# A change to a kernel

A Trainium2 kernel in raw Bass. Each change is traced through the code before it is run; then its result is given, and at the end why.

## The inputs

From the reference program:

~~~python
D_MODEL = 1024
BATCH = 1
SEQ = 256
DEPTH = 2
CONV_CH = D_MODEL // 2
CONV_WIDTH = 31
NSA_HEADS = 8
NSA_KV_HEADS = 2
HEAD_DIM = (D_MODEL // 2) // NSA_HEADS
CMP_BLOCK = 32
CMP_STRIDE = 16
CMP_HIDDEN = 256
SEL_BLOCK = 64
SEL_TOP_N = 16
WINDOW = 512
Q_BLOCK = 128
FORCE_SCORE = 1e4
SHORT_CONV_WIDTH = 3
MEM_LEN = 256
XA_HEADS = 4
XA_HEAD_DIM = D_MODEL // XA_HEADS
N_GROUPS = 4
EXPERTS_PER_GROUP = 8
N_EXPERTS = N_GROUPS * EXPERTS_PER_GROUP
EXPERT_HIDDEN = D_MODEL // 2
EXPERT_TOP_K = 2
DISPATCH_ROWS = 256
DN_ALPHA = (2 * DEPTH) ** 0.25
DN_BETA = (8 * DEPTH) ** -0.25
LN_EPS = 1e-5
NEG_INF = -1e30
KV_COLS = NSA_KV_HEADS * HEAD_DIM
EVEN_SPLIT_SIZES = (CONV_CH, CONV_CH, NSA_HEADS * HEAD_DIM, KV_COLS, KV_COLS, KV_COLS, KV_COLS, KV_COLS, KV_COLS, 3 * NSA_HEADS)
EVEN_IN_COLS = sum(EVEN_SPLIT_SIZES)
kernel_name = 'hybrid_conformer_nsa_shortconv_hmoe'
~~~

The reference program's inputs, by name, type and shape:

~~~text
x: float32 [1, 256, 1024]
mem: float32 [1, 256, 1024]
mem_wk: float32 [1024, 1024]
mem_wv: float32 [1024, 1024]
ev_w_in: float32 [1, 1024, 2328]
ev_conv_w: float32 [1, 31, 512]
ev_conv_b: float32 [1, 512]
ev_cnorm_g: float32 [1, 512]
ev_cnorm_b: float32 [1, 512]
ev_cmp_pe_k: float32 [1, 32, 64]
ev_cmp_w1_k: float32 [1, 2048, 256]
ev_cmp_w2_k: float32 [1, 256, 64]
ev_cmp_pe_v: float32 [1, 32, 64]
ev_cmp_w1_v: float32 [1, 2048, 256]
ev_cmp_w2_v: float32 [1, 256, 64]
ev_w_out: float32 [1, 1024, 1024]
od_w_in: float32 [1, 1024, 3072]
od_conv_w: float32 [1, 3, 1024]
od_w_out: float32 [1, 1024, 1024]
ln_mix_g: float32 [2, 1024]
ln_mix_b: float32 [2, 1024]
xa_wq: float32 [2, 1024, 1024]
xa_wo: float32 [2, 1024, 1024]
ln_xa_g: float32 [2, 1024]
ln_xa_b: float32 [2, 1024]
moe_wg: float32 [2, 1024, 4]
moe_bg: float32 [2, 4]
moe_we: float32 [2, 1024, 4, 8]
moe_be: float32 [2, 4, 8]
moe_w1: float32 [2, 32, 1024, 512]
moe_w3: float32 [2, 32, 1024, 512]
moe_w2: float32 [2, 32, 512, 1024]
ln_ffn_g: float32 [2, 1024]
ln_ffn_b: float32 [2, 1024]
~~~

## The kernel

This version passes the check below. Parts that the changes do not touch are left out, as marked.

~~~python
from contextlib import ExitStack
import concourse.bass as bass
from concourse import mybir
F32 = mybir.dt.float32
BF16 = mybir.dt.bfloat16
U32 = mybir.dt.uint32
I32 = mybir.dt.int32
ACT = mybir.ActivationFunctionType
ALU = mybir.AluOpType
AX = mybir.AxisListType.X
P = 128
D = 1024
S = 256
TT = S // P
KC = D // P
DEPTH = 2
# ... lines 17 to 21 left out
HD = (D // 2) // HEADS
CMP_STRIDE = 16
NCMP = (S - 32) // CMP_STRIDE + 1
XH = 4
# ... lines 26 to 35 stand in the diff
GELU_A = 0.044715
GELU_B = 0.7978845608028654
LN_COUNT = 3 * DEPTH
C_CB, C_CG, C_CN, C_OD, C_PK, C_PV, C_ALL = 0, 4, 8, 12, 36, 52, 68
class Steps:
    def __init__(self, eng, sem):
        self.eng, self.sem, self.n = eng, sem, 0
    def mark(self, ins):
        ins.then_inc(self.sem, 1)
        self.n += 1
        return self.n
    def wait(self, n=None):
        self.eng.wait_ge(self.sem, self.n if n is None else n)
    def do(self, ins):
        self.mark(ins)
        self.wait()
def program(nc, T, out):
    ctx = ExitStack()
    with ctx:
        def sb(name, shape, dt=F32):
            return ctx.enter_context(nc.sbuf_tensor(name, shape, dt))
        def sem(name):
            return ctx.enter_context(nc.semaphore(name))
        ring = sb("ring", [P, RING, 4096])
# ... lines 60 to 64 left out
        mem_kT = sb("mem_kT", [P, KC, S])
        mem_v = sb("mem_v", [P, TT, D])
        gb = sb("gb", [P, 2, D])
# ... lines 68 to 74 stand in the diff
        probT = sb("probT", [P, 2, 2, TT, S])
        z = prob[:, 0:1, :, :].rearrange("p o a (b s) -> p (o a) b s", b=2)
        ghid, gtmp = probT[0:64, 0, 0, 0, :], probT[0:64, 0, 0, 1, :]
# ... lines 78 to 86 left out
        ident = sb("ident", [P, P])
# ... lines 88 to 95 left out
        zero16 = sb("zero16", [P, 512], BF16)
        half = sb("half", [P, TT])
        iota = sb("iota", [P, CAP])
        eps = sb("eps", [P, 1])
        round_caps = sb("round_caps", [P, ROUNDS - 1])
# ... lines 101 to 112 left out
        ohg = sb("ohg", [P, TT, NG])
        esel = sb("esel", [P, TT, 8])
        etmp = sb("etmp", [P, TT, NG, EPG])
# ... lines 116 to 126 stand in the diff
            for names, sizes in shapes:
                n = 1
                for x_ in sizes:
                    n *= x_
                v_ = flat[:, at:at + n]
                at += n
                if len(sizes) > 1:
# ... lines 134 to 148 stand in the diff
        mv = sb("mv", [P, TT, 2])
        rstd = sb("rstd", [P, TT, 1])
        esum = sb("esum", [P, TT, NG])
        vare = sb("vare", [P, TT, 1])
        banks = [ctx.enter_context(nc.psum_tensor(f"bank{i}", [P, 512], F32)) for i in range(8)]
        loaded = [sem(f"loaded{i}") for i in range(RING)]
# ... lines 155 to 197 left out
        rounds_ready = sem("rounds_ready")
        held_over = sem("held_over")
        shift_done = [sem(f"shift_done{L}") for L in range(DEPTH)]
        class Family:
            def __init__(self, name):
                self.w1_used = sem(f"{name}_w1_used")
                self.hid_done = sem(f"{name}_hid_done")
# ... lines 205 to 211 stand in the diff
                self.y_done = sem(f"{name}_y_done")
                self.y_ready = sem(f"{name}_y_ready")
                self.scattered = sem(f"{name}_scattered")
                self.disp_built = sem(f"{name}_disp_built")
                self.disp_gated = sem(f"{name}_disp_gated")
                self.gather_done = sem(f"{name}_gather_done")
                self.gathered = sem(f"{name}_gathered")
        main = Family("first")
        over = [Family(f"more{L}") for L in range(DEPTH)]
        slot_of, slot_uses, slot_last = {}, [0] * RING, [None] * RING
        order = []
        bank_of, fills, rotation = {}, [0] * 8, [0]
        moe_base = []
        def slot(key):
            return ring[:, slot_of[key][0], :]
        def wait_loaded(eng, key):
            s, n = slot_of[key]
            eng.wait_ge(loaded[s], 16 * n)
        def claim(pe, key, bank=None):
            b = rotation[0] if bank is None else bank
            if bank is None:
                rotation[0] = (b + 1) % 8
            if fills[b]:
                pe.wait_ge(bank_drained[b], fills[b])
            fills[b] += 1
            bank_of[key] = (b, fills[b])
            return banks[b]
        def filled(ins, key):
            ins.then_inc(bank_filled[bank_of[key][0]], 1)
        def wait_filled(eng, key):
            b, n = bank_of[key]
            eng.wait_ge(bank_filled[b], n)
            return banks[b]
        def drained(ins, key):
            ins.then_inc(bank_drained[bank_of[key][0]], 1)
# ... lines 247 to 256 stand in the diff
        def _(sp):
            at = [0]
            def load(key, dst_view, src):
                s = at[0] % RING
                at[0] += 1
                last = slot_last[s]
                if last is not None:
                    sp.wait_ge(last[0], last[1])
# ... lines 265 to 268 left out
                sp.dma_start(dst_view(ring[:, s, :]), src).then_inc(loaded[s], 16)
# ... lines 270 to 275 left out
            sp.dma_start(x[:, :, :], T["x"][0].rearrange("(t p) d -> p t d", p=P)).then_inc(x_loaded, 16)
            load_cols("av", T["ev_w_in"][0], 0)
            load_cols("ag", T["ev_w_in"][0], 512)
            sp.dma_start(rows1[0:TAPS * CC, :], T["ev_conv_w"][0].rearrange("j (c p) -> (j c) p", p=P)).then_inc(rows_loaded, 16)
            for c, n in ((C_CB, "ev_conv_b"), (C_CG, "ev_cnorm_g"), (C_CN, "ev_cnorm_b")):
                sp.dma_start(rows2[c:c + CC, :], T[n][0].rearrange("(c p) -> c p", p=P)).then_inc(rows_loaded, 16)
            sp.dma_start(rows2[C_OD:C_OD + 24, :], T["od_conv_w"][0].rearrange("j (c p) -> (j c) p", p=P)).then_inc(rows_loaded, 16)
            for c, n in ((C_PK, "ev_cmp_pe_k"), (C_PV, "ev_cmp_pe_v")):
                sp.dma_start(rows2[c:c + 16, :], T[n][0].rearrange("(j l) d -> j (l d)", l=2)).then_inc(rows_loaded, 16)
            sp.dma_start(gb[:, :, :], T["mem"][0].rearrange("(t p) d -> p t d", p=P)).then_inc(mem_loaded, 16)
# ... lines 286 to 289 left out
            load_cols("mk1", T["mem_wk"], 512)
            for b, n in enumerate(("ev_cmp_w1_k", "ev_cmp_w1_v")):
                load(f"c{b}", lambda r: r.rearrange("p (j n) -> p j n", j=16),
                     T[n][0].rearrange("(j p) n -> p j n", p=P))
            load_cols("mv0", T["mem_wv"], 0)
# ... lines 295 to 301 stand in the diff
                    load_out("wo_mix0a", T["ev_w_out"][0], 0)
                    load_out("wo_mix0b", T["ev_w_out"][0], 512)
                else:
                    for h in range(2):
                        for part, c0 in (("c", D), ("h", 2 * D), ("b", 0)):
# ... lines 307 to 309 left out
                for h in range(2):
                    load_cols(f"xq{L}{h}", T["xa_wq"][L], 512 * h)
                for h in range(2):
                    load_out(f"xo{L}{'ab'[h]}", T["xa_wo"][L], 512 * h)
# ... lines 314 to 338 stand in the diff
                sp.dma_start(out[0, t * P:(t + 1) * P, :], x[:, t, :]).then_inc(stored, 16)
            sp.wait_ge(stored, 16 * TT)
        @block.tensor
        def _(pe):
            mm = nc.tensor.matmul
# ... lines 344 to 351 left out
            def transposed(key, src):
                for t in range(TT):
                    for h in range(2):
                        ps = claim(pe, (key, t, h))
                        if key[0] == "n" and h == 0:
                            if t == 1 or key[1] % 3 == 2:
                                keep_warm(ps, (20, 10)[t])
                            pe.wait_ge(n_ready, 2 * key[1] + t + 1)
# ... lines 360 to 577 left out
            for L in range(DEPTH):
# ... lines 579 to 652 left out
                for t in range(TT):
                    for h in range(2):
                        wait_drained(pe, (("n", 3 * L + 1), t, h))
                    for k in range(KC):
# ... lines 657 to 666 stand in the diff
                ps = claim(pe, ("pos", L))
                keep_warm(ps, 15)
                pe.wait_ge(mask_ready, L + 1)
                mm(ps[:, 0:NE], tri[:, :], mask[:, 0, :], start=True, stop=True)
                mm(ps[:, NE:2 * NE], tri[:, :], mask[:, 1, :], start=True, stop=False)
                mm(ps[:, NE:2 * NE], ones[:, :], mask[:, 0, :], start=False, stop=True)
                mm(ps[:, 64:64 + NE], ones[:, :], mask[:, 0, :], start=True, stop=False)
                filled(mm(ps[:, 64:64 + NE], ones[:, :], mask[:, 1, :], start=False, stop=True), ("pos", L))
                pe.wait_ge(bank_drained[7], fills[7])
                keep_warm(banks[7], 6)
# ... lines 677 to 785 stand in the diff
            eng.wait_ge(gb_loaded, 32 * (i + 1))
            if i < LN_COUNT - 1:
                for h in range(2):
                    wait_filled(eng, (("n", i), t, h))
            else:
                eng.wait_ge(n_ready, 2 * i + t + 1)
            st.do(ops.tensor_tensor(x[:, t, :], x[:, t, :], gb[:, 0, :], ALU.mult))
            ops.tensor_tensor(x[:, t, :], x[:, t, :], gb[:, 1, :], ALU.add).then_inc(x_ready[t], 1)
        def norm_dve(st, v, i):
            if i == 0:
                v.wait_ge(small_loaded, 16 * 12)
            def stats(t):
# ... lines 798 to 809 stand in the diff
                v.wait_ge(ln_rstd, 2 * i + t + 1)
                nc.vector.tensor_scalar(x[:, t, :], x[:, t, :], mv[:, t, 0:1], rstd[:, t, :], ALU.subtract, ALU.mult).then_inc(n_ready, 1)
            def to_xT(t):
# ... lines 813 to 818 left out
                drained(nc.vector.tensor_tensor(o, o, lngT[:, i, 1, 4:8].unsqueeze(2).to_broadcast([P, 4, P]), ALU.add), (("n", i), t, 1))
# ... lines 820 to 832 left out
        def norm_act(a, i):
            for t in range(TT):
                ps = wait_filled(a, (("n", i), t, 0))
                for k in range(4):
                    ins = nc.scalar.activation(xT[:, k, t * P:(t + 1) * P], ps[:, k * P:(k + 1) * P], ACT.Identity,
                                               scale=lngT[:, i, 0, k:k + 1], bias=lngT[:, i, 1, k:k + 1])
                drained(ins, (("n", i), t, 0))
        @block.vector
        def _(v):
            st = Steps(v, dve_step)
            tt, ts, stt, cp = nc.vector.tensor_tensor, nc.vector.tensor_scalar, nc.vector.scalar_tensor_tensor, nc.vector.tensor_copy
            nc.vector.memset(zero16[:, :], 0.0).then_inc(zero_ready, 1)
# ... lines 845 to 852 stand in the diff
                for h in range(2):
                    if h:
                        ps = wait_filled(v, (("x",), t, h))
                        drained(cp(xT[:, 4 * h:4 * h + 4, t * P:(t + 1) * P], ps[:, :].rearrange("p (k s) -> p k s", k=4)), (("x",), t, h))
            ps = wait_filled(v, ("cols",))
            ts(cw[:, 0:TAPS * CC], ps[:, 0:TAPS * CC], 0.5, None, ALU.mult)
            drained(cp(cols[:, :], ps[:, P:P + C_ALL]), ("cols",))
            wait_drained(v, ("cols",))
            for c in range(CC):
                v.wait_ge(sig_ready, c + 1)
                ps = banks[bank_of[("a", c)][0]]
                drained(stt(out=aT[:, c, PAD:PAD + S], in0=scr[:, c % 2, :], scalar=1.0, in1=ps[:, 0:S], op0=ALU.add, op1=ALU.mult), ("a", c))
            for t in range(TT):
                ps = wait_filled(v, (("mem",), t, 1))
                drained(cp(memT[:, 4:8, t * P:(t + 1) * P], ps[:, :].rearrange("p (k s) -> p k s", k=4)), (("mem",), t, 1))
# ... lines 868 to 877 left out
            for k in range(TAPS):
                for c in range(CC):
                    w = cw[:, k * CC + c:k * CC + c + 1]
                    src = aT[:, c, k:k + S]
# ... lines 882 to 989 left out
            for L in range(DEPTH):
# ... lines 991 to 1054 left out
                tt(rs[:, 2, :], top[:, :, 1, 1], top[:, :, 1, 0], ALU.subtract).then_inc(eexp_in, 1)
# ... lines 1056 to 1062 left out
                for t in range(TT):
                    ins = tt(mk[:, t, :, :], ohg[:, t, :].unsqueeze(2).to_broadcast([P, NG, EPG]),
                             esel[:, t, :].unsqueeze(1).to_broadcast([P, NG, EPG]), ALU.mult)
# ... lines 1066 to 1093 stand in the diff
                st.do(tt(rs[:, 4, :], rs[:, 4, :], rs[:, 1, :], ALU.mult))
                st.do(nc.vector.reciprocal(rs[:, 4, :], rs[:, 4, :]))
                st.do(tt(rs[:, 5, :], rs[:, 4, :], rs[:, 3, :], ALU.mult))
# ... lines 1097 to 1099 left out
                v.wait_ge(mask_ready, L + 1)
                st.do(tt(esel[:, :, :], e01[:, 0, :, :], e01[:, 1, :, :], ALU.add))
                for t in range(TT):
# ... lines 1103 to 1165 stand in the diff
            st = Steps(a, act_step)
            act, cp = nc.scalar.activation, nc.scalar.copy
            for t in range(TT):
                ps = wait_filled(a, (("x",), t, 0))
                drained(cp(xT[:, 0:4, t * P:(t + 1) * P], ps[:, :].rearrange("p (k s) -> p k s", k=4)), (("x",), t, 0))
            for c in range(CC):
# ... lines 1172 to 1174 left out
                act(scr[:, c % 2, :], ps[:, S:2 * S], ACT.Tanh, scale=0.5).then_inc(sig_ready, 1)
            for t in range(TT):
                ps = wait_filled(a, (("mem",), t, 0))
                drained(cp(memT[:, 0:4, t * P:(t + 1) * P], ps[:, :].rearrange("p (k s) -> p k s", k=4)), (("mem",), t, 0))
            a.wait_ge(consts_ready, 2)
            cp(causal16[:, :], causal[:, :])
            cp(ident16[:, :], ident[:, :]).then_inc(masks16_ready, 1)
            for j in range(2):
                ps = wait_filled(a, ("q", j))
                drained(nc.scalar.mul(qT[:, 2 * j:2 * j + 2, :], ps[:, :].rearrange("p (c s) -> p c s", c=2), HD ** -0.5), ("q", j))
# ... lines 1185 to 1252 left out
            for L in range(DEPTH):
# ... lines 1254 to 1265 left out
                def xexps(h):
# ... lines 1267 to 1272 left out
                    drained(act(prob[:, h % 2, 1, 0:S], ps[:, S:2 * S], ACT.Exp, bias=stat[:, o + 1:o + 2], accum_out=stat[:, o + 3:o + 4]), ("xs", L, h))
                def evac_xo(h):
                    ps = wait_filled(a, ("xo", L, h))
                    drained(cp(oT[:, 2 * h:2 * h + 2, :], ps[:, :].rearrange("p (c s) -> p c s", c=2)), ("xo", L, h))
# ... lines 1277 to 1285 left out
                for t in range(TT):
                    ins = act(esum[:, t, :], g8[:, t, 0:NG], ACT.Exp, bias=rs[:, 0, t:t + 1], accum_out=rs[:, 1, t:t + 1])
                    if t == 0:
                        st.mark(ins)
                ins.then_inc(gexp, 1)
# ... lines 1291 to 1321 stand in the diff
        def _(g):
            st = Steps(g, pool_step)
            ms, sel = nc.gpsimd.memset, nc.gpsimd.affine_select
            st.do(ms(ident[:, :], 0.0))
# ... lines 1326 to 1328 left out
            def small(dst, src):
                g.dma_start(dst, src).then_inc(small_loaded, 16)
# ... lines 1331 to 1335 left out
            for m in range(2):
                for s, n in enumerate(("ln_mix", "ln_xa", "ln_ffn")):
                    dst = lngT[:, :, m, :].rearrange("p (l s) k -> p s l k", s=3)[:, s, :, :]
                    g.dma_start(dst, T[f"{n}_{'gb'[m]}"].rearrange("l (p k) -> p l k", k=KC)).then_inc(small_loaded, 16)
            g.dma_start(rbias[:, :, 0:NG], T["moe_bg"].unsqueeze(0).to_broadcast([P, DEPTH, NG])).then_inc(bias_loaded, 16)
            g.dma_start(rbias[:, :, NG:NG + NE], T["moe_be"].rearrange("l g e -> l (g e)").unsqueeze(0).to_broadcast([P, DEPTH, NE])).then_inc(bias_loaded, 16)
# ... lines 1342 to 1393 left out
~~~

## The check

Each version is built for the chip and then run in the instruction-level simulator with its race detector on. The run must end, and the outputs must be finite and agree with the reference within bounds. A version can fail by a data race, a semaphore race, a deadlock, NaN or inf, wrong values, a read of memory that it has not written, or a refusal by the build. The simulator fills memory that was never written with NaN and refuses most reads of bytes that still belong to an earlier tile.

## Change 1, to the kernel above

~~~diff
--- before.py
+++ after.py
@@ -26,10 +26,12 @@
 NG = 4
 EPG = 8
 NE = NG * EPG
-CAP = 64
-PAIRS = NE // 2
+CAP = 32
+Q = 4
 ROUNDS = S // CAP
 RING = 6
+SETS = RING // 3
+TURNS = NE // SETS
 ALPHA = (2 * DEPTH) ** 0.25
 EPS = 1e-5
 NEG = -1e30
@@ -68,7 +70,7 @@
         qT = sb("qT", [P, CC, S])
         aT = sb("aT", [P, CC, PAD + S])
         kT = sb("kT", [P, 2, 2 * S])
-        xgT = kT[:, :, :].rearrange("p a b -> p (a b)").rearrange("p (k s) -> p k s", k=KC)
+        xgT = kT[:, :, :].rearrange("p a b -> p (a b)")[:, 0:KC * CAP].rearrange("p (k s) -> p k s", k=KC)
         blocks = sb("blocks", [P, 2, 16, 2, 16])
         v_sb = sb("v_sb", [P, TT, 2, P])
         prob = sb("prob", [P, 2, 2, 2 * S])
@@ -116,11 +118,11 @@
         e01 = sb("e01", [P, 2, TT, EPG])
         rs = sb("rs", [P, 8, TT])
         mask = sb("mask", [P, TT, NE])
-        place = sb("place", [P, TT, NE + 2])
-        gate = sb("gate", [P, TT, NE + 2])
-        counts = sb("counts", [P, 4, PAIRS])
-        rounds = sb("rounds", [P, PAIRS, 2], I32)
-        shifted = sb("shifted", [P, TT, 2])
+        place = sb("place", [P, TT, NE])
+        gate = sb("gate", [P, TT, NE])
+        counts = sb("counts", [P, 4, NE])
+        rounds = sb("rounds", [P, NE, 2], I32)
+        shifted = sb("shifted", [P, TT, 1])
         def carve(t, shapes):
             flat = t[:].rearrange({3: "p a b -> p (a b)", 4: "p a b c -> p (a b c)", 5: "p a b c d -> p (a b c d)"}[len(t.shape)])
             at, found = 0, []
@@ -134,15 +136,15 @@
                     v_ = v_.rearrange(f"p ({names}) -> p {names}", **dict(zip(names.split(), sizes)))
                 found.append(v_)
             return found
-        hid, hidT, th, u512 = carve(probT, [("n", (512,)), ("c s", (4, P)), ("n", (512,)), ("n", (512,))])
+        hid, hidT, th, glu = carve(probT, [("n", (P,)), ("c s", (4, CAP)), ("n", (P,)), ("n", (P,))])
         y, comb, disp, dispg = carve(prob, [
-            ("n", (D,)),
+            ("n", (D // Q,)),
             ("n", (S,)),
-            ("t e s", (TT, 2, CAP)),
-            ("t e s", (TT, 2, CAP))])
-        more_disp, more_dispg = carve(blocks, [("t e s", (TT, 2, CAP)), ("t e s", (TT, 2, CAP))])
-        (more_xgT,) = carve(qT, [("k s", (KC, P))])
-        (more_y,) = carve(aT, [("n", (D,))])
+            ("t s", (TT, CAP)),
+            ("t q s", (TT, Q, CAP))])
+        more_disp, more_dispg = carve(blocks, [("t s", (TT, CAP)), ("t q s", (TT, Q, CAP))])
+        (more_xgT,) = carve(qT, [("k s", (KC, CAP))])
+        (more_y,) = carve(aT, [("n", (D // Q,))])
         more_comb = scr[:, 0, :]
         u = sb("u", [P, S])
         bn = sb("bn", [P, TT, 2, 6])
@@ -205,7 +207,6 @@
                 self.tanh_done = sem(f"{name}_tanh_done")
                 self.glu_done = sem(f"{name}_glu_done")
                 self.hidden_ready = sem(f"{name}_hidden_ready")
-                self.hidT_done = sem(f"{name}_hidT_done")
                 self.hidT_ready = sem(f"{name}_hidT_ready")
                 self.comb_done = sem(f"{name}_comb_done")
                 self.comb_ready = sem(f"{name}_comb_ready")
@@ -247,10 +248,10 @@
         def wait_drained(eng, key):
             b, n = bank_of[key]
             eng.wait_ge(bank_drained[b], n)
-        def load_rounds(eng, pair):
-            at_ = rounds[0:1, bass.ds(pair, 1), :] if not isinstance(pair, int) else rounds[0:1, pair:pair + 1, :]
+        def load_rounds(eng, e):
+            at_ = rounds[0:1, bass.ds(e, 1), :] if not isinstance(e, int) else rounds[0:1, e:e + 1, :]
             n = eng.value_load(at_[:, 0, 0:1], min_val=0, max_val=ROUNDS - 1)
-            before = eng.value_load(at_[:, 0, 1:2], min_val=0, max_val=8)
+            before = eng.value_load(at_[:, 0, 1:2], min_val=0, max_val=TT * S // CAP)
             return n, before
         block = ctx.enter_context(nc.Block())
         @block.sync
@@ -295,7 +296,7 @@
             load_cols("mv1", T["mem_wv"], 512)
             PARTS = (("moe_w1", "w1_used"), ("moe_w3", "hid_done"), ("moe_w2", "y_done"))
             def expert_weights(name, L, i, j):
-                w = T[name][L].rearrange("(i j) a b -> i j a b", j=2)[i, j]
+                w = T[name][L].rearrange("(i j) a b -> i j a b", j=SETS)[i, j]
                 return w.rearrange("(p k) n -> p (k n)", p=P)
             for L in range(DEPTH):
                 if L == 0:
@@ -314,25 +315,27 @@
                 for s in range(RING):
                     if slot_last[s] is not None:
                         sp.wait_ge(slot_last[s][0], slot_last[s][1])
-                    sp.dma_start(ring[:, s, :], expert_weights(PARTS[s // 2][0], L, 0, s % 2)).then_inc(loaded[s], 16)
+                    sp.dma_start(ring[:, s, :], expert_weights(PARTS[s % 3][0], L, 0, s // 3)).then_inc(loaded[s], 16)
                 moe_base.append(list(slot_uses))
                 sp.wait_ge(rounds_ready, L + 1)
-                with sp.Fori(1, PAIRS) as i:
-                    n, before = load_rounds(sp, i - 1)
-                    for s in range(RING):
-                        if s % 2 == 0:
+                e0 = L * NE
+                with sp.Fori(1, TURNS) as i:
+                    for j in range(SETS):
+                        n, before = load_rounds(sp, i * SETS + (j - SETS))
+                        for m in range(3):
                             with sp.If(n > 0):
-                                sp.wait_ge((over[L].w1_used, over[L].hid_done, over[L].y_done)[s // 2], before + n)
+                                sp.wait_ge((over[L].w1_used, over[L].hid_done, over[L].y_done)[m], before + n)
                                 sp.sem_inc(held_over, 1)
-                            sp.wait_ge((main.w1_used, main.hid_done, main.y_done)[s // 2], i + L * PAIRS)
-                        sp.dma_start(ring[:, s, :], expert_weights(PARTS[s // 2][0], L, i, s % 2)).then_inc(loaded[s], 16)
-                n, before = load_rounds(sp, PAIRS - 1)
-                with sp.If(n > 0):
-                    sp.wait_ge(over[L].scattered, before + n)
-                    sp.sem_inc(held_over, 1)
+                            sp.wait_ge((main.w1_used, main.hid_done, main.y_done)[m], i * SETS + (e0 + j - SETS + 1))
+                            sp.dma_start(ring[:, 3 * j + m, :], expert_weights(PARTS[m][0], L, i, j)).then_inc(loaded[3 * j + m], 16)
+                for j in range(SETS):
+                    n, before = load_rounds(sp, NE - SETS + j)
+                    with sp.If(n > 0):
+                        sp.wait_ge(over[L].scattered, before + n)
+                        sp.sem_inc(held_over, 1)
                 for s in range(RING):
-                    slot_uses[s] += PAIRS
-                    slot_last[s] = ((main.w1_used, main.hid_done, main.y_done)[s // 2], (L + 1) * PAIRS)
+                    slot_uses[s] += TURNS
+                    slot_last[s] = ((main.w1_used, main.hid_done, main.y_done)[s % 3], e0 + NE - SETS + s // 3 + 1)
                 at[0] = 0
             for t in reversed(range(TT)):
                 sp.wait_ge(x_ready[t], LN_COUNT)
@@ -657,10 +660,7 @@
                         ins = mm(ps[:, t * 64:t * 64 + NG + NE], xT[:, k, t * P:(t + 1) * P], wr[:, L, k, :],
                                  start=(k == 0), stop=(k == KC - 1))
                 filled(ins, ("lg", L))
-                acc = []
-                for t in range(TT):
-                    for h in range(2):
-                        acc.append(claim(pe, ("f", 3 * L + 2, t, h), bank=2 * t + h))
+                acc = [claim(pe, ("f", 3 * L + 2, q), bank=q) for q in range(Q)]
                 for a in acc:
                     mm(a[:, :], zero16[:, 0:P], zero16[:, :], start=True, stop=False, skip_group_check=True)
                 rotation[0] = 4
@@ -677,109 +677,95 @@
                 for b in range(4, 7):
                     pe.wait_ge(bank_drained[b], fills[b])
                 rotation[0] = 4
-                b1, b3 = banks[4:6]
-                bY = banks[6:8]
+                bX, b1, b3, bY = banks[4:8]
+                qs = [slice(q * CAP, (q + 1) * CAP) for q in range(Q)]
                 def gather(fam, d):
+                    for t in range(TT):
+                        for q in range(Q):
+                            w = D // Q
+                            ins = mm(bX[qs[q], 0:w], d[:, t, :], x[:, t, q * w:(q + 1) * w], start=(t == 0), stop=(t == TT - 1))
+                    ins.then_inc(fam.gather_done, 1)
+                def hidden(fam, m, slot_, xg):
+                    w = ring[:, slot_, :].rearrange("p (k n) -> p k n", k=KC)
                     for k in range(KC):
-                        for t in range(TT):
-                            src = x[:, t, :].rearrange("p (q k) -> p k q", k=KC)[:, k, :]
-                            ins = mm(bY[k // 4][:, (k % 4) * P:(k % 4 + 1) * P], src, d[:, t, :, :].rearrange("p e s -> p (e s)"),
-                                     start=(t == 0), stop=(t == TT - 1))
-                        if k % 4 == 3:
-                            ins.then_inc(fam.gather_done, 1)
-                def hidden(fam, m, xg):
-                    for k in range(KC):
-                        for j in range(2):
-                            w = ring[:, 2 * m + j, :].rearrange("p (k n) -> p k n", k=KC)
-                            ins = mm((b1, b3)[m][j * CAP:(j + 1) * CAP, :], xg[:, k, j * CAP:(j + 1) * CAP], w[:, k, :],
+                        for q in range(Q):
+                            ins = mm((b1, b3)[m][qs[q], 0:P], xg[:, k, :], w[:, k, q * P:(q + 1) * P],
                                      start=(k == 0), stop=(k == KC - 1))
                     ins.then_inc((fam.w1_used, fam.hid_done)[m], 1)
                 def turn(fam, dg):
+                    for t in range(TT):
+                        ins = nc.tensor.transpose(bY[:, S + t * P:S + (t + 1) * P], dg[:, t, :, :].rearrange("p q s -> p (q s)"), ident[:, :])
+                    ins.then_inc(fam.comb_done, 1)
+                def results(fam, slot_):
+                    w = ring[:, slot_, :].rearrange("p (c n) -> p c n", c=4)
+                    n = D // Q
                     for c in range(4):
-                        ins = nc.tensor.transpose(b1[:, c * P:(c + 1) * P], hid[:, :].rearrange("p (q c) -> p c q", c=4)[:, c, :], ident[:, :])
-                    ins.then_inc(fam.hidT_done, 1)
-                    for t in range(TT):
-                        ins = nc.tensor.transpose(b3[:, t * P:(t + 1) * P], dg[:, t, :, :].rearrange("p e s -> p (e s)"), ident[:, :])
-                    ins.then_inc(fam.comb_done, 1)
-                def results(fam):
-                    for c in range(4):
-                        for h in range(2):
-                            for j in range(2):
-                                w = ring[:, 4 + j, :].rearrange("p (c n) -> p c n", c=4)
-                                ins = mm(bY[h][j * CAP:(j + 1) * CAP, :], hidT[:, c, j * CAP:(j + 1) * CAP],
-                                         w[:, c, h * 512:(h + 1) * 512], start=(c == 0), stop=(c == 3))
+                        for q in range(Q):
+                            ins = mm(bY[qs[q], 0:n], hidT[:, c, :], w[:, c, q * n:(q + 1) * n], start=(c == 0), stop=(c == 3))
                     ins.then_inc(fam.y_done, 1)
                 def scatter(fam, cb, yy):
                     for t in range(TT):
-                        for h in range(2):
-                            ins = mm(acc[2 * t + h][:, :], cb[:, t * P:(t + 1) * P], yy[:, h * 512:(h + 1) * 512],
+                        for q in range(Q):
+                            n = D // Q
+                            ins = mm(acc[q][:, t * n:(t + 1) * n], cb[qs[q], t * P:(t + 1) * P], yy[qs[q], :],
                                      start=False, stop=False, skip_group_check=True)
                     ins.then_inc(fam.scattered, 1)
-                p0 = L * PAIRS
-                g0 = L * (PAIRS + 1)
+                e0 = L * NE
                 for t in range(TT):
                     pe.wait_ge(x_ready[t], 3 * L + 2)
-                pe.wait_ge(main.disp_built, p0 + 1)
+                pe.wait_ge(main.disp_built, e0 + 1)
                 gather(main, disp)
-                def pair(i, last):
-                    n1 = i + (L * PAIRS + 1)
-                    pe.wait_ge(main.gathered, i * 2 + 2 * (p0 + 1))
-                    for m in range(2):
-                        for j in range(2):
-                            s = 2 * m + j
-                            pe.wait_ge(loaded[s], (i + (moe_base[L][s] + 1)) * 16)
-                        if m == 1:
-                            pe.wait_ge(main.comb_ready, i + (g0 + 1))
-                        hidden(main, m, xgT)
-                    pe.wait_ge(main.y_ready, i + (g0 + 1))
+                def expert(i, j, last):
+                    e = i * SETS + j
+                    n1 = i * SETS + (e0 + j + 1)
+                    ready = [(i + (moe_base[L][3 * j + m] + 1)) * 16 for m in range(3)]
+                    pe.wait_ge(main.gathered, n1)
+                    pe.wait_ge(loaded[3 * j], ready[0])
+                    hidden(main, 0, 3 * j, xgT)
+                    pe.wait_ge(loaded[3 * j + 1], ready[1])
+                    hidden(main, 1, 3 * j + 1, xgT)
+                    pe.wait_ge(main.disp_gated, n1)
+                    turn(main, dispg)
                     if not last:
-                        pe.wait_ge(main.disp_built, i + (p0 + 2))
+                        pe.wait_ge(main.disp_built, n1 + 1)
                         gather(main, disp)
-                    pe.wait_ge(main.hidden_ready, n1)
-                    pe.wait_ge(main.disp_gated, i + (p0 + 1))
-                    turn(main, dispg)
+                    pe.wait_ge(loaded[3 * j + 2], ready[2])
+                    pe.wait_ge(main.comb_ready, n1)
+                    pe.wait_ge(main.hidT_ready, n1)
+                    results(main, 3 * j + 2)
+                    pe.wait_ge(main.y_ready, n1)
                     scatter(main, comb, y)
-                    for s in (4, 5):
-                        pe.wait_ge(loaded[s], (i + (moe_base[L][s] + 1)) * 16)
-                    pe.wait_ge(main.hidT_ready, n1)
-                    if not last:
-                        pe.wait_ge(main.gathered, i * 2 + 2 * (p0 + 2))
-                    results(main)
                     pe.wait_ge(rounds_ready, L + 1)
-                    n, before = load_rounds(pe, i)
-                    with pe.Fori(0, ROUNDS - 1) as q:
-                        with pe.If(n > q):
-                            fam = over[L]
-                            k1 = before + q + 1
-                            pe.wait_ge(main.y_ready, i + (g0 + 2))
-                            pe.wait_ge(main.comb_ready, i + (g0 + 2))
-                            pe.wait_ge(fam.disp_built, k1)
-                            gather(fam, more_disp)
-                            pe.wait_ge(fam.gathered, k1 * 2)
-                            hidden(fam, 0, more_xgT)
-                            hidden(fam, 1, more_xgT)
-                            pe.wait_ge(fam.hidden_ready, k1)
-                            pe.wait_ge(fam.disp_gated, k1)
-                            turn(fam, more_dispg)
-                            pe.wait_ge(fam.hidT_ready, k1)
-                            results(fam)
-                            pe.wait_ge(fam.y_ready, k1)
-                            pe.wait_ge(fam.comb_ready, k1)
-                            scatter(fam, more_comb, more_y)
-                with pe.Fori(0, PAIRS - 1) as i:
-                    pair(i, False)
-                pair(PAIRS - 1, True)
-                pe.wait_ge(main.y_ready, g0 + PAIRS + 1)
-                pe.wait_ge(main.comb_ready, g0 + PAIRS + 1)
-                for t in range(TT):
-                    for h in range(2):
-                        a = acc[2 * t + h][:, :]
-                        ins = mm(a, comb[:, t * P:(t + 1) * P], y[:, h * 512:(h + 1) * 512], start=False, stop=False,
-                                 skip_group_check=True)
-                        if t == TT - 1 and h == 1:
-                            ins.then_inc(main.scattered, 1)
-                        filled(mm(a, zero16[:, 0:P], zero16[:, :], start=False, stop=True, skip_group_check=True),
-                               ("f", 3 * L + 2, t, h))
+                    n, before = load_rounds(pe, e)
+                    with pe.If(n > 0):
+                        with pe.Fori(0, ROUNDS - 1) as r:
+                            with pe.If(n > r):
+                                fam = over[L]
+                                k1 = before + r + 1
+                                if not last:
+                                    pe.wait_ge(main.gathered, n1 + 1)
+                                pe.wait_ge(fam.disp_built, k1)
+                                gather(fam, more_disp)
+                                pe.wait_ge(fam.gathered, k1)
+                                hidden(fam, 0, 3 * j, more_xgT)
+                                hidden(fam, 1, 3 * j + 1, more_xgT)
+                                pe.wait_ge(fam.disp_gated, k1)
+                                turn(fam, more_dispg)
+                                pe.wait_ge(fam.comb_ready, k1)
+                                pe.wait_ge(fam.hidT_ready, k1)
+                                results(fam, 3 * j + 2)
+                                pe.wait_ge(fam.y_ready, k1)
+                                scatter(fam, more_comb, more_y)
+                            pe.nop()
+                        pe.nop()
+                with pe.Fori(0, TURNS - 1) as i:
+                    for j in range(SETS):
+                        expert(i, j, False)
+                for j in range(SETS):
+                    expert(TURNS - 1, j, j == SETS - 1)
+                for q in range(Q):
+                    filled(mm(acc[q][:, :], zero16[:, 0:P], zero16[:, :], start=False, stop=True, skip_group_check=True),
+                           ("f", 3 * L + 2, q))
                 if L + 1 < DEPTH:
                     transposed(("n", 3 * L + 2), x)
         def gain_bias(eng, ops, st, i, t):
@@ -798,12 +784,24 @@
                 if i:
                     v.wait_ge(x_ready[t], i)
                 for h in range(2):
-                    key = ("f", i, t, h)
-                    ps = wait_filled(v, key)
-                    xx = x[:, t, h * 512:(h + 1) * 512]
-                    drained(nc.vector.scalar_tensor_tensor(out=xx, in0=xx, scalar=ALPHA, in1=ps[:, :], op0=ALU.mult, op1=ALU.add), key)
-                    wait_drained(v, key)
-                    st.mark(nc.vector.bn_stats(out=bn[:, t, h, :], in_=xx))
+                    if i % 3 == 2:
+                        n = D // Q
+                        for q in (2 * h, 2 * h + 1):
+                            ps = wait_filled(v, ("f", i, q))
+                            xx = x[:, t, q * n:(q + 1) * n]
+                            ins = nc.vector.scalar_tensor_tensor(out=xx, in0=xx, scalar=ALPHA, in1=ps[:, t * n:(t + 1) * n], op0=ALU.mult, op1=ALU.add)
+                            if t == TT - 1:
+                                drained(ins, ("f", i, q))
+                                wait_drained(v, ("f", i, q))
+                            else:
+                                st.do(ins)
+                    else:
+                        key = ("f", i, t, h)
+                        ps = wait_filled(v, key)
+                        xx = x[:, t, h * 512:(h + 1) * 512]
+                        drained(nc.vector.scalar_tensor_tensor(out=xx, in0=xx, scalar=ALPHA, in1=ps[:, :], op0=ALU.mult, op1=ALU.add), key)
+                        wait_drained(v, key)
+                    st.mark(nc.vector.bn_stats(out=bn[:, t, h, :], in_=x[:, t, h * 512:(h + 1) * 512]))
                 st.wait()
                 nc.vector.bn_aggr(out=mv[:, t, :], in_=bn[:, t, :, :].rearrange("p a b -> p (a b)")).then_inc(ln_stats, 1)
             def plain(t):
@@ -845,8 +843,6 @@
             nc.vector.memset(aT[:, :, 0:PAD], 0.0)
             nc.vector.memset(blocks[:, :, :, :, :], 0.0)
             nc.vector.memset(g8[:, :, :], NEG)
-            nc.vector.memset(place[:, :, NE:NE + 2], -1.0)
-            nc.vector.memset(gate[:, :, NE:NE + 2], 0.0)
             st.do(nc.vector.memset(pc[:, :, :, :], 0.0))
             zeros_set = st.n
             for t in range(TT):
@@ -1066,28 +1062,29 @@
                     if t == 0:
                         st.mark(ins)
                 ins.then_inc(mask_ready, 1)
-                def place_of(t_, pair):
-                    return t_[:, :, bass.ds(pair * 2, 2)] if not isinstance(pair, int) else t_[:, :, 2 * pair:2 * pair + 2]
+                def place_of(t_, e):
+                    return t_[:, :, bass.ds(e, 1)] if not isinstance(e, int) else t_[:, :, e:e + 1]
                 def build(fam, d, places):
-                    return tt(d, iota[:, :].unsqueeze(1).unsqueeze(1).to_broadcast([P, TT, 2, CAP]),
-                              places.unsqueeze(3).to_broadcast([P, TT, 2, CAP]), ALU.is_equal).then_inc(fam.disp_built, 1)
-                def weight(fam, d, dg, pair):
-                    tt(dg, d, place_of(gate, pair).unsqueeze(3).to_broadcast([P, TT, 2, CAP]), ALU.mult).then_inc(fam.disp_gated, 1)
-                def take(fam, xg, h):
-                    cp(xg[:, 4 * h:4 * h + 4, :], banks[6 + h][:, :].rearrange("p (k s) -> p k s", k=4)).then_inc(fam.gathered, 1)
+                    return tt(d, iota[:, :].unsqueeze(1).to_broadcast([P, TT, CAP]),
+                              places.to_broadcast([P, TT, CAP]), ALU.is_equal).then_inc(fam.disp_built, 1)
+                def weight(fam, d, dg, e):
+                    tt(dg, d.unsqueeze(2).to_broadcast([P, TT, Q, CAP]),
+                       place_of(gate, e).unsqueeze(3).to_broadcast([P, TT, Q, CAP]), ALU.mult).then_inc(fam.disp_gated, 1)
+                def take(fam, xg):
+                    nc.vector.transpose(xg, banks[4][:, 0:S].rearrange("p (q k) -> p k q", k=KC)).then_inc(fam.gathered, 1)
                 def silu_in(fam):
-                    stt(out=u512, in0=th, scalar=1.0, in1=banks[4][:, :], op0=ALU.add, op1=ALU.mult).then_inc(fam.glu_done, 1)
+                    stt(out=glu, in0=th, scalar=1.0, in1=banks[5][:, 0:P], op0=ALU.add, op1=ALU.mult).then_inc(fam.glu_done, 1)
                 def glu_out(fam):
-                    stt(out=hid, in0=u512, scalar=0.5, in1=banks[5][:, :], op0=ALU.mult, op1=ALU.mult).then_inc(fam.hidden_ready, 1)
-                nc.vector.memset(comb, 0.0).then_inc(main.comb_ready, 1)
-                nc.vector.memset(y, 0.0).then_inc(main.y_ready, 1)
+                    stt(out=hid, in0=glu, scalar=0.5, in1=banks[6][:, 0:P], op0=ALU.mult, op1=ALU.mult).then_inc(fam.hidden_ready, 1)
+                def turn(fam):
+                    nc.vector.transpose(hidT, hid.rearrange("p (q c) -> p c q", c=4)).then_inc(fam.hidT_ready, 1)
                 ps = wait_filled(v, ("pos", L))
                 pv = ps[:, 0:2 * NE].rearrange("p (t e) -> p t e", t=TT)
                 st.do(stt(out=place[:, :, 0:NE], in0=pv, scalar=1.0, in1=mask[:, :, :], op0=ALU.add, op1=ALU.mult))
                 st.do(ts(place[:, :, 0:NE], place[:, :, 0:NE], -1.0, None, ALU.add))
-                p0 = L * PAIRS
+                e0 = L * NE
                 build(main, disp, place_of(place, 0))
-                drained(nc.vector.tensor_reduce(counts[:, 0, :], ps[:, 64:64 + NE].rearrange("p (i j) -> p i j", j=2), AX, ALU.max), ("pos", L))
+                drained(cp(counts[:, 0, :], ps[:, 64:64 + NE]), ("pos", L))
                 v.wait_ge(gexp, L + 1)
                 v.wait_ge(eexp, L + 1)
                 st.do(ts(rs[:, 4, :], rs[:, 3, :], 1.0, None, ALU.add))
@@ -1103,63 +1100,71 @@
                     st.mark(tt(gate[:, t, 0:NE].rearrange("p (g e) -> p g e", g=NG), ohg[:, t, :].unsqueeze(2).to_broadcast([P, NG, EPG]),
                                esel[:, t, :].unsqueeze(1).to_broadcast([P, NG, EPG]), ALU.mult))
                 st.wait()
-                v.wait_ge(main.disp_built, p0 + 1)
+                v.wait_ge(main.disp_built, e0 + 1)
                 weight(main, disp, dispg, 0)
-                for h in range(2):
-                    v.wait_ge(main.gather_done, 2 * p0 + h + 1)
-                    take(main, xgT, h)
+                v.wait_ge(main.gather_done, e0 + 1)
+                take(main, xgT)
+                v.wait_ge(main.disp_gated, e0 + 1)
+                build(main, disp, place_of(place, 1))
                 wait_drained(v, ("pos", L))
                 st.do(ts(counts[:, 1, :], counts[:, 0, :], float(CAP), None, ALU.is_gt))
-                for r_ in (2, 3):
+                for r_ in range(2, ROUNDS):
                     st.do(stt(out=counts[:, 1, :], in0=counts[:, 0, :], scalar=float(r_ * CAP), in1=counts[:, 1, :], op0=ALU.is_gt, op1=ALU.add))
                 st.do(nc.vector.tensor_copy(rounds[:, :, 0], counts[:, 1, :]))
                 a_, b_ = 1, 2
-                for step in (1, 2, 4, 8):
+                for step in (1, 2, 4, 8, 16):
                     st.mark(cp(counts[:, b_, 0:step], counts[:, a_, 0:step]))
-                    st.do(tt(counts[:, b_, step:PAIRS], counts[:, a_, step:PAIRS], counts[:, a_, 0:PAIRS - step], ALU.add))
+                    st.do(tt(counts[:, b_, step:NE], counts[:, a_, step:NE], counts[:, a_, 0:NE - step], ALU.add))
                     a_, b_ = b_, (3 if a_ == 1 else a_)
                 st.mark(nc.vector.memset(rounds[:, 0, 1:2], 0))
-                cp(rounds[:, 1:PAIRS, 1], counts[:, a_, 0:PAIRS - 1]).then_inc(rounds_ready, 1)
+                cp(rounds[:, 1:NE, 1], counts[:, a_, 0:NE - 1]).then_inc(rounds_ready, 1)
                 v.wait_ge(rounds_ready, L + 1)
-                def pair(i, last):
-                    n1 = i + (L * PAIRS + 1)
-                    if not last:
-                        v.wait_ge(main.disp_gated, i + (p0 + 1))
-                        v.wait_ge(main.gather_done, i * 2 + 2 * (p0 + 1))
-                        build(main, disp, place_of(place, i + 1))
+                def expert(i, j, left):
+                    e = i * SETS + j
+                    n1 = i * SETS + (e0 + j + 1)
                     v.wait_ge(main.tanh_done, n1)
                     silu_in(main)
                     v.wait_ge(main.glu_done, n1)
+                    v.wait_ge(main.hid_done, n1)
                     glu_out(main)
-                    if not last:
-                        for h in range(2):
-                            v.wait_ge(main.gather_done, i * 2 + (2 * (p0 + 1) + h + 1))
-                            take(main, xgT, h)
+                    v.wait_ge(main.hidden_ready, n1)
+                    turn(main)
+                    if left > 0:
+                        v.wait_ge(main.gather_done, n1 + 1)
+                        take(main, xgT)
                         v.wait_ge(main.comb_done, n1)
-                        v.wait_ge(main.disp_built, i + (p0 + 2))
-                        weight(main, disp, dispg, i + 1)
-                    n, before = load_rounds(v, i)
-                    with v.Fori(0, ROUNDS - 1) as q:
-                        with v.If(n > q):
-                            fam = over[L]
-                            k1 = before + q + 1
-                            v.wait_ge(main.y_done, n1)
-                            ts(shifted[:, :, :], place_of(place, i), round_caps[:, bass.ds(q, 1)], None, ALU.subtract).then_inc(shift_done[L], 1)
-                            v.wait_ge(shift_done[L], k1)
-                            build(fam, more_disp, shifted[:, :, :])
-                            for h in range(2):
-                                v.wait_ge(fam.gather_done, k1 * 2 - 1 + h)
-                                take(fam, more_xgT, h)
-                            v.wait_ge(fam.disp_built, k1)
-                            weight(fam, more_disp, more_dispg, i)
-                            v.wait_ge(fam.disp_gated, k1)
-                            v.wait_ge(fam.tanh_done, k1)
-                            silu_in(fam)
-                            v.wait_ge(fam.glu_done, k1)
-                            glu_out(fam)
-                with v.Fori(0, PAIRS - 1) as i:
-                    pair(i, False)
-                pair(PAIRS - 1, True)
+                        v.wait_ge(main.disp_built, n1 + 1)
+                        weight(main, disp, dispg, e + 1)
+                    if left > 1:
+                        v.wait_ge(main.disp_gated, n1 + 1)
+                        build(main, disp, place_of(place, e + 2))
+                    n, before = load_rounds(v, e)
+                    with v.If(n > 0):
+                        with v.Fori(0, ROUNDS - 1) as r:
+                            with v.If(n > r):
+                                fam = over[L]
+                                k1 = before + r + 1
+                                ts(shifted[:, :, :], place_of(place, e), round_caps[:, bass.ds(r, 1)], None, ALU.subtract).then_inc(shift_done[L], 1)
+                                v.wait_ge(shift_done[L], k1)
+                                build(fam, more_disp, shifted[:, :, :])
+                                v.wait_ge(fam.gather_done, k1)
+                                take(fam, more_xgT)
+                                v.wait_ge(fam.disp_built, k1)
+                                weight(fam, more_disp, more_dispg, e)
+                                v.wait_ge(fam.tanh_done, k1)
+                                silu_in(fam)
+                                v.wait_ge(fam.glu_done, k1)
+                                v.wait_ge(fam.hid_done, k1)
+                                glu_out(fam)
+                                v.wait_ge(fam.hidden_ready, k1)
+                                turn(fam)
+                            v.nop()
+                        v.nop()
+                with v.Fori(0, TURNS - 1) as i:
+                    for j in range(SETS):
+                        expert(i, j, 2)
+                for j in range(SETS):
+                    expert(TURNS - 1, j, SETS - 1 - j)
                 norm_dve(st, v, 3 * L + 2)
         @block.scalar
         def _(a):
@@ -1291,31 +1296,29 @@
                 a.wait_ge(eexp_in, L + 1)
                 act(rs[:, 3, :], rs[:, 2, :], ACT.Exp).then_inc(eexp, 1)
                 def first_half(fam, n1):
-                    a.wait_ge(fam.hid_done, n1)
-                    act(th, banks[4][:, :], ACT.Tanh, scale=0.5).then_inc(fam.tanh_done, 1)
-                def second_half(fam, n1, cb, yy, last=None):
-                    a.wait_ge(fam.hidT_done, n1)
-                    cp(hidT[:, :, :], banks[4][:, :].rearrange("p (c s) -> p c s", c=4)).then_inc(fam.hidT_ready, 1)
+                    a.wait_ge(fam.w1_used, n1)
+                    act(th, banks[5][:, 0:P], ACT.Tanh, scale=0.5).then_inc(fam.tanh_done, 1)
+                def second_half(fam, n1, cb, yy):
                     a.wait_ge(fam.comb_done, n1)
-                    if last is not None:
-                        a.wait_ge(fam.scattered, last)
-                    cp(cb, banks[5][:, 0:S]).then_inc(fam.comb_ready, 1)
+                    cp(cb, banks[7][:, S:2 * S]).then_inc(fam.comb_ready, 1)
                     a.wait_ge(fam.y_done, n1)
-                    for h in range(2):
-                        ins = cp(yy[:, h * 512:(h + 1) * 512], banks[6 + h][:, :])
-                    ins.then_inc(fam.y_ready, 1)
-                g0 = L * (PAIRS + 1)
-                with a.Fori(0, PAIRS) as i:
-                    n1 = i + (L * PAIRS + 1)
-                    first_half(main, n1)
-                    second_half(main, n1, comb, y, i + (g0 + 1))
-                    a.wait_ge(rounds_ready, L + 1)
-                    n, before = load_rounds(a, i)
-                    with a.Fori(0, ROUNDS - 1) as q:
-                        with a.If(n > q):
-                            k1 = before + q + 1
-                            first_half(over[L], k1)
-                            second_half(over[L], k1, more_comb, more_y)
+                    cp(yy, banks[7][:, 0:D // Q]).then_inc(fam.y_ready, 1)
+                e0 = L * NE
+                with a.Fori(0, TURNS) as i:
+                    for j in range(SETS):
+                        n1 = i * SETS + (e0 + j + 1)
+                        first_half(main, n1)
+                        second_half(main, n1, comb, y)
+                        a.wait_ge(rounds_ready, L + 1)
+                        n, before = load_rounds(a, i * SETS + j)
+                        with a.If(n > 0):
+                            with a.Fori(0, ROUNDS - 1) as r:
+                                with a.If(n > r):
+                                    k1 = before + r + 1
+                                    first_half(over[L], k1)
+                                    second_half(over[L], k1, more_comb, more_y)
+                                a.nop()
+                            a.nop()
                 if L + 1 < DEPTH:
                     norm_act(a, 3 * L + 2)
         @block.gpsimd
~~~

### Trace

1. The hunks, in order.
- Constants: CAP 32, Q 4, ROUNDS 8, SETS 2, TURNS 16; PAIRS goes.
- `xgT` shrinks to 256 columns of `kT`, shape [P, 8, 32].
- `place`, `gate` lose two columns; `counts`, `rounds` widen to NE.
- Carves: `hid`, `hidT`, `th`, `glu` 128 each; `y` 256, `comb` 256, `disp` 64, `dispg` 256.
- `hidT_done` is removed; `load_rounds` goes per expert, bound 16.
- SP: slot 3j+m holds part m of expert 2i+j, with new waits.
- PE: `acc[q]` in banks 0 to 3; bX, b1, b3, bY in banks 4 to 7; four 32-partition tiles; waits reordered.
- `norm_dve`: keys ("f", i, q) for i%3 == 2.
- Two memsets go.
- DVE: `take` and `turn` become `nc.vector.transpose`; the memsets of `comb` and `y` go; the loop is per expert.
- ACT: tanh from bank 5 after `w1_used`; both copies from bank 7; the `scattered` wait goes.

2. Layouts. `gather` writes bX[q·32+s, c] = x[token, q·256+c]. `take` views it as "p (q k) -> p k q" with k=8 and transposes 32×32 blocks, the form that the Trainium skill, "VectorE: DVE Perf Modes", gives for this engine. So xg[q·32+a, k, s] is feature q·256+8a+k = 8p+k, which matches `"(p k) n -> p (k n)"` for w1. `hidden` puts unit q·128+n at partition q·32+s. `turn` gives hidT[q·32+a, c, s] = unit q·128+4a+c = 4p+c, the row layout of w2. `results` leaves column q·256+n at partition q·32+s. The transposed `dispg` repeats the gates in each quadrant, so `cb[qs[q], ...]` and `yy[qs[q], :]` contract over the same 32 slots. The index algebra holds throughout.

3. Operands. The scatter's row tiles each write their own bank `acc[q]`; the column tiles start at 0, 32, 64, 96. `gather` interleaves four groups in bank 4, but in different quadrants, so each `start` clears only its own bits. Whether the builder takes a strided PSUM source for `nc.vector.transpose`, or partition 96, the Trainium skill does not say for this builder. `prob` needs 832 of 2048 columns, `blocks` 320 of 1024.

4. Counts, L=0. DVE builds `disp` for experts 0 and 1 in the prologue, then e+2 while `left > 1`: 30 loop experts build 2 to 31, total 32. `gather_done`, `gathered`, `disp_gated` each count 1 + 31 = 32, so e0 = 32 fits layer 1. SP at i=1, j=0 loads rounds of expert 0 and waits `w1_used` ≥ 1; at i=15, j=1 it waits ≥ 30 for expert 29. `slot_last` gives 31 for slots 0 to 2 and 32 for slots 3 to 5. The prefix sum alternates rows 1→2→3→2→3→2 and ends with a_ = 2. Overflow rounds total at most 512/32 = 16, the new bound. `round_caps` and `iota` are filled in lines left out.

5. Deadlock? Expert 0: PE waits `gathered` 1 (prologue), runs both `hidden`, waits `disp_gated` 1 (prologue), `turn`, waits `disp_built` 2 (prologue), gathers, waits `comb_ready` 1 and `hidT_ready` 1. ACT gives tanh, then the comb copy; DVE gives `hidT_ready` after `tanh_done` and `hid_done`. DVE then waits `gather_done` 2, already issued. Expert 1's `disp_gated` 2 comes from DVE's expert 0. No cycle appears.

6. Bank 5: can ACT and DVE meet? `silu_in` follows `v.wait_ge(main.tanh_done, n1)`. The next `hidden(main, 0, ...)` follows `hidT_ready` n1, which follows `hidden_ready` and `glu_done`; banks 5 and 6 are both covered by that chain.

7. Bank 4. Gather e+1 must follow take e: `pe.wait_ge(main.gathered, n1)` opens the expert. Take e+1 overwrites `xgT`, read by `hidden`: DVE waited `hid_done` n1 before it. The overflow gather waits `gathered` n1+1 when not last; for the last expert n1 already covers it.

8. Bank 7, columns 256 to 511. `turn` of e+1 against ACT's comb copy of e: closed by `pe.wait_ge(main.comb_ready, n1)`. Against the y copy: `y_ready` n1 precedes the scatter. ACT's comb copy against `results`: the same `comb_ready` wait stands before it. At entry, `pe.wait_ge(bank_drained[7], fills[7])` remains.

9. The removed `a.wait_ge(fam.scattered, last)`. ACT overwrites `comb` for e+1 after `comb_done` n1+1, raised by a transpose issued after scatter e. The Trainium skill, "TensorE: Matmul & The Clock Gate", states that matmuls start and end in program order and that a transpose is a matmul, so scatter e has finished. `y` follows `y_done` n1+1 likewise. `hidT` is rewritten after `hid_done` n1+1, later than `results` e. Both `comb` and `y` are written by ACT before their first read, so the dropped memsets are not missed.

10. `disp` and `dispg`. The in-loop `build` of e+2 overwrites `disp`, read by gather e+1 and weight e+1: waits `gather_done` n1+1 and `disp_gated` n1+1 stand before it. `weight` e+1 waits `comb_done` n1. The prologue build of expert 1 waits both at e0+1.

11. Overflow path, reached when an expert gets more than 32 of 512 assignments (mean 16). The old `v.wait_ge(fam.disp_gated, k1)` is dropped. Round k1+1's `build` rewrites `more_disp`, which `weight` k1 read. Nobody on DVE waits on that increment directly. DVE does wait `tanh_done` and `hid_done` k1, but both are raised before PE's `pe.wait_ge(fam.disp_gated, k1)`, so they carry nothing. This is write after read on one in-order queue, with several waited DVE instructions between (`glu_done`, `hidden_ready`, `shift_done`); the measured hazard in the Trainium skill, "VectorE: DVE Perf Modes", is read after write. `weight` k1+1 over `more_dispg`: `gather_done` k1+1 follows `turn` k1 on PE. The dropped `v.wait_ge(main.y_done, n1)` guarded `hid`; `fam.tanh_done` k1 now follows `results` e on PE, which covers `hid` and `hidT`.

12. First writes at layer entry. `more_y` in `aT`, `more_xgT` in `qT`, `hid` in `probT` keep their homes, and all sit after the router. `more_comb` is `scr[:, 0, :]`, written by ACT before the scatter.

13. `norm_dve`. For t=0 each bank is read and marked with `st.do`; for t=1 it is drained once, matching one fill. `acc[q][:, t*n:(t+1)*n]` holds columns q·256 onward of tile t, matching `xx`. The write to `x` follows the closing matmuls, later than every gather. The call order of `stats` is left out.

14. Weighing. Layouts, counts and bank hand-overs close on printed lines. The riskiest new access is ACT's overwrite of `comb` without the `scattered` wait, closed by `a.wait_ge(fam.comb_done, n1)` and matmul order. Open but unproven: a build refusal of the PSUM-source transpose or the nested control flow, then the `more_disp` reuse under repeated overflow. No printed line gives a certain fault, so the forecast is a pass.

Verdict before the run: it passes the check (chance of passing: 57 in 100).

### Result

The version passed the check. It also gave the right result on a Trainium2 chip.

## Why change 1 passed

A near version failed with a data race:

~~~text
PsumBankConflict: PSUM bank conflict (core 0): PE WRITE(bank0) and the earlier PE WRITE(bank0) both use PSUM bank 0, partitions 0-31, and nothing orders them: the earlier instruction is PE instruction #899 and engine PE is only synchronized with PE instructions through #898. PSUM collision: two Tensor Engine matmuls from different row tiles (stationary operands at SBUF partitions 0 and 32, tiling mode 32x128) write the same PSUM bank quadrant (partitions 0-127 and 0-127) without ordering. The PE array runs different row tiles of one tiling mode concurrently; on trn2 this is NRT error 1004 (PSUM_COLLISION) at 4 or more fp32 columns per matmul and silently wrong sums at 1-2 columns.
[cut]
~~~

From that version to this one (the hunks that bear on the fault; one other is left out):

~~~diff
--- before.py
+++ after.py
@@ -661,8 +661,5 @@
                                  start=(k == 0), stop=(k == KC - 1))
                 filled(ins, ("lg", L))
-                acc = []
-                for t in range(TT):
-                    for h in range(2):
-                        acc.append(claim(pe, ("f", 3 * L + 2, t, h), bank=2 * t + h))
+                acc = [claim(pe, ("f", 3 * L + 2, q), bank=q) for q in range(Q)]
                 for a in acc:
                     mm(a[:, :], zero16[:, 0:P], zero16[:, :], start=True, stop=False, skip_group_check=True)
@@ -708,8 +705,9 @@
                     ins.then_inc(fam.y_done, 1)
                 def scatter(fam, cb, yy):
-                    for q, t in ((0, 0), (2, 0), (1, 1), (3, 1), (1, 0), (3, 0), (0, 1), (2, 1)):
-                        n = D // Q
-                        ins = mm(acc[2 * t + q // 2][:, (q % 2) * n:(q % 2 + 1) * n], cb[qs[q], t * P:(t + 1) * P], yy[qs[q], :],
-                                 start=False, stop=False, skip_group_check=True)
+                    for t in range(TT):
+                        for q in range(Q):
+                            n = D // Q
+                            ins = mm(acc[q][:, t * n:(t + 1) * n], cb[qs[q], t * P:(t + 1) * P], yy[qs[q], :],
+                                     start=False, stop=False, skip_group_check=True)
                     ins.then_inc(fam.scattered, 1)
                 e0 = L * NE
@@ -766,9 +764,7 @@
                 for j in range(SETS):
                     expert(TURNS - 1, j, j == SETS - 1)
-                for t in range(TT):
-                    for h in range(2):
-                        a = acc[2 * t + h][:, :]
-                        filled(mm(a, zero16[:, 0:P], zero16[:, :], start=False, stop=True, skip_group_check=True),
-                               ("f", 3 * L + 2, t, h))
+                for q in range(Q):
+                    filled(mm(acc[q][:, :], zero16[:, 0:P], zero16[:, :], start=False, stop=True, skip_group_check=True),
+                           ("f", 3 * L + 2, q))
                 if L + 1 < DEPTH:
                     transposed(("n", 3 * L + 2), x)
@@ -789,10 +785,22 @@
                     v.wait_ge(x_ready[t], i)
                 for h in range(2):
-                    key = ("f", i, t, h)
-                    ps = wait_filled(v, key)
-                    xx = x[:, t, h * 512:(h + 1) * 512]
-                    drained(nc.vector.scalar_tensor_tensor(out=xx, in0=xx, scalar=ALPHA, in1=ps[:, :], op0=ALU.mult, op1=ALU.add), key)
-                    wait_drained(v, key)
-                    st.mark(nc.vector.bn_stats(out=bn[:, t, h, :], in_=xx))
+                    if i % 3 == 2:
+                        n = D // Q
+                        for q in (2 * h, 2 * h + 1):
+                            ps = wait_filled(v, ("f", i, q))
+                            xx = x[:, t, q * n:(q + 1) * n]
+                            ins = nc.vector.scalar_tensor_tensor(out=xx, in0=xx, scalar=ALPHA, in1=ps[:, t * n:(t + 1) * n], op0=ALU.mult, op1=ALU.add)
+                            if t == TT - 1:
+                                drained(ins, ("f", i, q))
+                                wait_drained(v, ("f", i, q))
+                            else:
+                                st.do(ins)
+                    else:
+                        key = ("f", i, t, h)
+                        ps = wait_filled(v, key)
+                        xx = x[:, t, h * 512:(h + 1) * 512]
+                        drained(nc.vector.scalar_tensor_tensor(out=xx, in0=xx, scalar=ALPHA, in1=ps[:, :], op0=ALU.mult, op1=ALU.add), key)
+                        wait_drained(v, key)
+                    st.mark(nc.vector.bn_stats(out=bn[:, t, h, :], in_=x[:, t, h * 512:(h + 1) * 512]))
                 st.wait()
                 nc.vector.bn_aggr(out=mv[:, t, :], in_=bn[:, t, :, :].rearrange("p a b -> p (a b)")).then_inc(ln_stats, 1)
~~~

The place most open to failure is `scatter`. Its stationary operands `cb[qs[q], t * P:(t + 1) * P]` start at partitions 0, 32, 64 and 96, so the four values of q are four row tiles, and each writes all 128 output partitions. The message gives the rule: different row tiles of one tiling mode may not write one bank and quadrant at once, and program order does not keep them apart.

The near version wrote to `acc[2 * t + q // 2]`, so q = 0 and q = 1 shared a bank. At t = 0 both land in bank 0, from partitions 0 and 32, as the message states. Issuing three other matmuls between `(0, 0)` and `(1, 0)` gave no ordering.

This version writes `mm(acc[q][:, t * n:(t + 1) * n], ...)` with `bank=q`. In `scatter` each bank receives one row tile only, and the two token tiles take columns 0 to 255 and 256 to 511. `norm_dve` follows the new layout: it reads `ps[:, t * n:(t + 1) * n]` under key `("f", i, q)` and drains each bank once, at `t == TT - 1`. The chip run gave the right result as well.

The trace in hindsight. Step 3 decided it: "The scatter's row tiles each write their own bank `acc[q]`", with step 13 matching the reader. It gave one line, no rule, and step 14 named the `comb` overwrite as riskier; the near version failed at the bank choice.

The result settles the doubts of steps 3 and 14 about the build: the build accepts the strided PSUM source for `nc.vector.transpose`, partition 96 and the nested control flow. Step 11's `more_disp` reuse stands in this passing version; no message shows whether repeated overflow rounds ran. Steps 4 and 13 flagged left-out lines (`round_caps`, `iota`, the order of `stats`); step 12's "all sit after the router" rested on left-out lines unflagged.

To carry over. When a change cuts a matmul's contraction into 32-partition slices, list for each matmul the start partition of its operands and its output bank. Two different row tiles of one tiling mode must not write the same bank and quadrant unless a semaphore wait or an explicit drain lies between them; spacing them in issue order is not enough.
